# A change to a kernel

A Trainium2 kernel in Tile for eight cores. Each change is traced through the code before it is run; then its result is given, and at the end why.

## The inputs

From the reference program:

~~~python
D_MODEL = 1024
BATCH = 1
SEQ = 1024
DEPTH = 1
D_MIX = D_MODEL
HEAD_DIM = 128
GM_HEADS = 4
GM_WIDTH = GM_HEADS * HEAD_DIM
GM_CHUNK = 128
DN_HEADS = 4
DN_DK = 128
DN_DV = 128
DN_KEY = DN_HEADS * DN_DK
DN_VAL = DN_HEADS * DN_DV
DN_CHUNK = 64
CONV_W = 4
D_IN = 2 * GM_WIDTH + 2 * DN_KEY + 2 * DN_VAL + 2 * DN_HEADS
N_EXPERTS = 32
TOP_K = 4
D_FF = D_MODEL
SWIGLU_LIMIT = 7.0
SWIGLU_ALPHA = 1.702
MOE_BLOCK = 128
EPS = 1e-6
kernel_name = "hymba_gmlp_gdn_moe_layer"
_drawn_inputs = setup_float32
def setup_float32(seed: int = 0) -> dict:
    key = jax.random.key(0)
    ks = jax.random.split(key, 20)
    f32 = jnp.float32
    nrm = lambda k, shape, scale: jax.random.normal(k, shape, f32) * scale
    gain = lambda k, shape: 1.0 + 0.02 * jax.random.normal(k, shape, f32)
    dt = jnp.exp(jax.random.uniform(ks[8], (DEPTH, DN_HEADS), f32, np.log(1e-3), np.log(1e-1)))
    return {
        "x": nrm(ks[0], (BATCH, SEQ, D_MODEL), 1.0),
        "norm_mix_g": gain(ks[1], (DEPTH, D_MODEL)),
        "w_in": nrm(ks[2], (DEPTH, D_MODEL, D_IN), D_MODEL ** -0.5),
        "gm_norm_g": gain(ks[3], (DEPTH, GM_HEADS, HEAD_DIM)),
        "gm_ws": nrm(ks[4], (DEPTH, GM_HEADS, GM_CHUNK, GM_CHUNK), GM_CHUNK ** -0.5),
        "gm_bs": gain(ks[5], (DEPTH, GM_HEADS, GM_CHUNK)),
        "dn_conv_w": nrm(ks[6], (DEPTH, CONV_W, 3 * DN_KEY), CONV_W ** -0.5),
        "dn_a_log": jnp.log(jax.random.uniform(ks[7], (DEPTH, DN_HEADS), f32, 1.0, 16.0)),
        "dn_dt_bias": dt + jnp.log(-jnp.expm1(-dt)),
        "dn_norm_g": gain(ks[9], (DEPTH, DN_DV)),
        "w_out": nrm(ks[10], (DEPTH, D_MIX, D_MODEL), D_MIX ** -0.5),
        "norm_ffn_g": gain(ks[11], (DEPTH, D_MODEL)),
        "router_w": nrm(ks[12], (DEPTH, D_MODEL, N_EXPERTS), D_MODEL ** -0.5),
        "router_b": nrm(ks[13], (DEPTH, N_EXPERTS), 0.01),
        "exp_w_gu": nrm(ks[14], (DEPTH, N_EXPERTS, D_MODEL, 2 * D_FF), D_MODEL ** -0.5),
        "exp_b_gu": nrm(ks[15], (DEPTH, N_EXPERTS, 2 * D_FF), 0.01),
        "exp_w_down": nrm(ks[16], (DEPTH, N_EXPERTS, D_FF, D_MODEL), D_FF ** -0.5),
        "exp_b_down": nrm(ks[17], (DEPTH, N_EXPERTS, D_MODEL), 0.01),
        "final_norm_g": gain(ks[18], (D_MODEL,)),
    }
def setup_float32(seed=0):
    import zlib
    import numpy as np
    out = dict(_drawn_inputs(seed))
    spreads = {}
    factors = {'gm_norm_g': 2.924, 'exp_b_gu': 8.0, 'exp_b_down': 8.0, 'final_norm_g': 2.9}
    for name, (base, spread) in spreads.items():
        noise = np.random.default_rng([zlib.crc32(name.encode()), seed]).standard_normal(out[name].shape)
        drawn = base * np.exp(spread * noise) if base else spread * noise
        out[name] = __import__('jax').numpy.asarray(drawn.astype(out[name].dtype))
    for name, factor in factors.items():
        out[name] = (out[name] * factor).astype(out[name].dtype)
    return out
def setup_inputs():
    return {k: jnp.asarray(v).astype(jnp.bfloat16) for k, v in setup_float32(0).items()}
~~~

## The kernel

This version passes the check below. Parts that the changes do not touch are left out, as marked.

~~~python
import concourse.bass as bass
from concourse import mybir
from concourse.libnrt import PhysicalAddress, get_dma_mask_from_physical, logical_to_physical_core_id
F32 = mybir.dt.float32
BF = mybir.dt.bfloat16
U32 = mybir.dt.uint32
I32 = mybir.dt.int32
AF = mybir.ActivationFunctionType
OP = mybir.AluOpType
PSUM = bass.MemoryType.PSUM
GROUPS = [list(range(8))]
EPS = 1e-6
W = 256
NJ = W // 128
NEARLY = 5
NLATER = 3
TRASH = 1024
WARM = 16
def input_shard_spec():
    ax = ("core_a", "core_b", "hbm")
    return {
        "exp_w_gu": (None, ax, None, None),
        "exp_b_gu": (None, ax, None),
        "exp_w_down": (None, ax, None, None),
    }
def kernel(tc, ins, outs):
    nc = tc.nc
    out = outs[0]
    V, A, G, T, S = nc.vector, nc.scalar, nc.gpsimd, nc.tensor, nc.sync
# ... lines 30 to 33 left out
    hn_all = nc.dram_tensor("hn_all", [1024, 1024], BF)
    partial = [nc.dram_tensor(f"partial{n}", [1024 + 256, 512], BF) for n in range(2)]
    const_cm = tc.tile_pool(name="const", bufs=1)
    const = const_cm.__enter__()
    wpool_cm = tc.tile_pool(name="wexp", bufs=5)
    wpool = wpool_cm.__enter__()
    ps_cm = tc.tile_pool(name="ps", bufs=1, space=PSUM)
    psp = ps_cm.__enter__()
    turn = [0]
    def bank(i, shape, dt=F32):
        return psp.tile(shape, dt, name=f"bank{i}", tag=f"bank{i}")
    def ps(shape, dt=F32):
        turn[0] = (turn[0] + 1) % 8
        return bank(turn[0], shape, dt)
    def cst(shape, dt, name):
        return const.tile(shape, dt, name=name, tag=name)
    tables = {"switch": None, "used": []}
    def nosync(first, then):
        tc.add_manual_dep(then.ins, first.ins.name,
                          mybir.DependencyInfo(mybir.DependencyClass.NoSync, mybir.DependencyReason.DATA),
                          reason="activation table")
    def sync(first, then):
        tc.add_manual_dep(then.ins, first.ins.name,
                          mybir.DependencyInfo(mybir.DependencyClass.Sync, mybir.DependencyReason.DATA), reason="order")
    def table(name):
        sw = A.preload_act_table_set(name)
        for u in tables["used"]:
            nosync(u, sw)
        if tables["switch"] is not None:
            nosync(tables["switch"], sw)
        tables["switch"], tables["used"] = sw, []
    def act_fn(*args, **kw):
        r_ = A.activation(*args, **kw)
        nosync(tables["switch"], r_)
        tables["used"].append(r_)
        return r_
    epsc = cst([128, 1], F32, "epsc")
    V.memset(epsc[:], EPS)
    def rsqrt(out_, in_, scale):
        act_fn(out_, in_, AF.Ln, bias=epsc[0:out_.shape[0], :], scale=scale)
        return act_fn(out_, out_, AF.Exp, scale=-0.5)
    mhalf = cst([128, 4], F32, "mhalf")
    G.memset(mhalf[:], -0.5)
    def power(out_, in_):
        return G.tensor_tensor(out_, in_, mhalf[:, 0:in_.shape[1]], OP.pow)
    x = ins["x"]
    w3 = ins["w_in"][0].rearrange("(k p) c -> p k c", p=128)
    S1 = tc.tile_pool(name="s1", bufs=1)
    cur = [S1.__enter__()]
    def sb(shape, dt, name, tag=None, pool=None):
        return (pool or cur[0]).tile(shape, dt, name=name, tag=tag or name)
    mixers = cur[0]
    SE = tc.tile_pool(name="se", bufs=1, side="right")
    early = SE.__enter__()
    def se(shape, dt, name, tag=None):
        return early.tile(shape, dt, name=name, tag=tag or name)
# ... lines 90 to 123 left out
    for g2 in range(2):
        V.memset(Tz[g2][:], 0.0)
    id_bf = cst([128, 128], BF, "id_bf")
    G.affine_select(out=id_bf[:], in_=ones_bf[:], pattern=[[-1, 128]], compare_op=OP.is_equal,
                    fill=0.0, base=0, channel_multiplier=1)
    flag = sb([128, 1], F32, "flag")
    fl_i = sb([128, 8], F32, "fl_i")
    G.iota(fl_i[:], pattern=[[1, 8]], base=0, channel_multiplier=0, allow_small_or_imprecise_dtypes=True)
    G.tensor_copy(flag[:, 0:1], fl_i[:, bass.ds(half, 1)])
    tri = sb([128, 128], BF, "tri")
# ... lines 134 to 136 left out
    G.affine_select(out=tri[:], in_=ones_bf[:], pattern=[[1, 128]], compare_op=OP.is_ge, fill=0.0,
                    base=0, channel_multiplier=-1)
    G.affine_select(out=gtx[:], in_=ones_bf[:], pattern=[[-1, 128]], compare_op=OP.is_ge, fill=0.0,
                    base=-1, channel_multiplier=1)
# ... lines 141 to 143 left out
    for i in range(WARM):
        T.matmul(pwarm[:], lhsT=ones_bf[:], rhs=ones_bf[:].unsqueeze(1).to_broadcast([128, 4, 128]), start=True, stop=True)
        if i == WARM // 2:
            T.transpose(vecs_ps[:], rows[:], id_bf[0:20, 0:20])
    V.tensor_copy(vecs[:, 0:20], vecs_ps[:])
    gmix, cw, bs, gffn = vecs[:, 0:8], vecs[:, 8:20], vecs[:, 20:24], vecs[:, 24:32]
    dg = se([128, 3, 4, 128], BF, "dg")
    def diagonals(i):
        for j in range(4):
            G.tensor_scalar(dg[:, i, j, :], id_bf[:], cw[:, 4 * i + j:4 * i + j + 1], 0.5 if i == 1 else None, OP.mult,
                            *([OP.mult] if i == 1 else []))
    for i in (1, 2, 0):
        diagonals(i)
    DD = [sb([128, 2, 2, 128], BF, f"DD{g2}") for g2 in range(2)]
    for li in range(7):
# ... lines 159 to 163 left out
        if li == 0:
            for g2 in range(2):
                G.tensor_copy(DD[g2][:].rearrange("p a c t -> p (a c) t"), id_bf[:].unsqueeze(1).to_broadcast([128, 4, 128]))
    ss = sb([128, 4], F32, "ss")
    sq = wgm[:, 0:2, :]
# ... lines 169 to 171 left out
    for c in range(4):
# ... lines 173 to 178 left out
        for k in range(8):
            T.transpose(pt[k // 2][:, k % 2, c, :], xt[:, c, k * 128:(k + 1) * 128], id_bf[:])
        if c % 2:
            for k in range(8):
# ... lines 183 to 187 left out
        if c == 0:
            pth = bank(6, [128, 8, 4], BF)
            for k in range(8):
                T.transpose(pth[:, k, :], xh[:, k * 128:(k + 1) * 128], id_bf[0:4, 0:4])
            hx = sb([128, 8, 4], F32, "hx")
            V.tensor_copy(hx[:], pth[:])
# ... lines 194 to 198 left out
            pth2 = bank(6, [128, 4])
            T.matmul(pth2[:], lhsT=ones_f[:], rhs=hqs[:], start=True, stop=True)
            rrh = sb([128, 4], F32, "rrh")
            rsqrt(rrh[:], pth2[:], 1.0 / 1024)
# ... lines 203 to 228 left out
    S.dma_start(fing[:], ins["final_norm_g"].rearrange("(o d) -> o d", o=1).to_broadcast([128, 1024]))
    wexp = [[None] * 3 for _ in range(4)]
    def expert_part(n):
        e, i = n // 3, n % 3
        if i < 2:
            return ins["exp_w_gu"][0, e].rearrange("(k p) c -> p k c", p=128)[:, :, i * 1024:(i + 1) * 1024]
        return ins["exp_w_down"][0, e].rearrange("(k p) c -> p k c", p=128)
    def load_expert_half(n, h, after=None, behind=None):
        e, i = n // 3, n % 3
        if h == 0:
            pool = wpool2 if NEARLY <= n < NEARLY + NLATER else wpool
            wexp[e][i] = pool.tile([128, 8, 1024], BF, name="wexp", tag="wexp")
        ks = slice(4 * h, 4 * h + 4)
        if after is not None:
            held = G.tensor_copy(wexp[e][i][:, 4 * h, 0:1], after)
            if behind is not None:
                nosync(behind, held)
        load = S.dma_start(wexp[e][i][:, ks, :], expert_part(n)[:, ks, :])
        if n > NEARLY - 1:
            if len(queued) > 1:
# ... lines 249 to 253 left out
    def load_expert_part(n, after=None, behind=None):
        for h in range(2):
            load_expert_half(n, h, after, behind)
# ... lines 257 to 315 left out
    def project(i, b0, b1):
        pp = [bank(b0, [128, 260]), bank(b1, [128, 256])]
        for h, (lo, hi) in enumerate(halves):
            for k in range(8):
                T.matmul(pp[h][:, 0:hi - lo], lhsT=wqkv[:, k, i, :], rhs=xT[:, k, lo:hi], start=(k == 0), stop=(k == 7))
            if h:
                V.tensor_copy(pre[:, i, lo:hi], pp[h][:, 0:hi - lo])
            else:
                A.activation(pre[:, i, lo:hi], pp[h][:, 0:hi - lo], AF.Copy)
    def convolve(i, pc, h):
        hs = slice(h * 256, (h + 1) * 256)
        for j in range(4):
            T.matmul(pc[:, hs], lhsT=dg[:, i, j, :], rhs=pre[:, i, h * 256 + j:h * 256 + j + 256], start=(j == 0), stop=(j == 3))
        return hs
    def squares(i, pn, h):
        hs = slice(h * 256, (h + 1) * 256)
        V.tensor_tensor(sqk[:, hs], act[:, i, hs], act[:, i, hs], OP.mult)
        for c in (2 * h, 2 * h + 1):
            T.matmul(pn[:, c:c + 1], lhsT=sqk[:, c * 128:(c + 1) * 128], rhs=ones_bf[:, 0:1], start=True, stop=True)
    project(1, 5, 6)
    pck = bank(7, [128, 512])
# ... lines 337 to 340 left out
    LT = sb([128, 4, 128], BF, "LT")
    for h in range(2):
# ... lines 343 to 347 left out
        for c in (2 * h, 2 * h + 1):
            T.matmul(pG[:, c, :], lhsT=kT[:, c * 128:(c + 1) * 128], rhs=kT[:, c * 128:(c + 1) * 128], start=True, stop=True)
        V.tensor_scalar(rden[:, c2], pn[:, c2], EPS, None, OP.add)
        V.reciprocal(dd[:, c2], rden[:, c2])
# ... lines 352 to 354 left out
    def even(ap, s_, w=0):
        return ap.rearrange("p c (b w f) -> p c b w f", w=2, f=s_)[:, :, :, w, :]
    for li in range(7):
        s_ = 1 << li
        for g2 in range(2):
# ... lines 360 to 365 left out
            for c in range(2):
                T.matmul(p_t4[:, c], lhsT=LT[:, 2 * g2 + c, :], rhs=De[:, c], start=True, stop=True)
            for c in range(2):
                V.tensor_tensor(Te[:, c], p_t4[:, c], lvl[:, li, :].rearrange("p (b f) -> p b f", f=s_), OP.mult)
# ... lines 370 to 372 left out
            elif li < 6:
                for c in range(2):
                    T.matmul(pD4[0][:, c], lhsT=id_bf[:], rhs=De[:, c], start=True, stop=False)
                    T.matmul(pD4[0][:, c], lhsT=Dt[:, c, :], rhs=Te[:, c], start=False, stop=True)
                A.activation(De, pD4[0], AF.Copy)
            for c in range(2):
                T.matmul(pD4[1][:, c], lhsT=id_bf[:], rhs=Do[:, c], start=True, stop=False)
                T.matmul(pD4[1][:, c], lhsT=Tn[:, c, :], rhs=Do[:, c], start=False, stop=True)
            A.activation(Do, pD4[1], AF.Copy)
    rk = sb([128, 4], F32, "rk")
# ... lines 383 to 393 left out
    for c in range(4):
        T.transpose(pk[:, c, :], kT[:, c * 128:(c + 1) * 128], id_bf[:])
    for c in range(4):
        V.tensor_scalar(rhs[:, c, 0:128], pk[:, c, :], eg[:, c:c + 1], None, OP.mult)
# ... lines 398 to 405 left out
    for c in range(4):
        T.transpose(pv2[:, c, :], vT[:, c * 128:(c + 1) * 128], id_bf[:])
    for c in range(4):
        V.tensor_scalar(rhs[:, c, 128:256], pv2[:, c, :], nk[:, c:c + 1], None, OP.mult)
# ... lines 410 to 415 left out
    for c in range(4):
        T.matmul(pA[:, c, :], lhsT=kT[:, c * 128:(c + 1) * 128], rhs=qT[:, c * 128:(c + 1) * 128], start=True, stop=True)
        V.scalar_tensor_tensor(ak[:, c, 0:128], pA[:, c, :], rk[:, c:c + 1], decm[:, c, :], OP.mult, OP.mult)
    qd = egr
# ... lines 420 to 458 left out
        gst.update(gb=gb, gss=gss)
    bgu = cst([128, 64], F32, "bgu")
    def gmlp_tail(behind):
# ... lines 462 to 467 left out
        vecs2_ps = bank(0, [128, 12], BF)
        T.transpose(vecs2_ps[:], rows2[:], id_bf[0:12, 0:12])
        nosync(behind, V.tensor_copy(vecs[:, 20:32], vecs2_ps[:]))
        pw = bank(4, [128, 4, 128], BF)
        for h in range(4):
            T.transpose(pw[:, h, :], ws[:, h, :], id_bf[:])
        nosync(behind, V.tensor_tensor(wsT, pw[:], tri[:].unsqueeze(1).to_broadcast([128, 4, 128]), OP.mult))
        G.tensor_tensor(rwf[:], rw[:], gffn[:].unsqueeze(2).to_broadcast([128, 8, 32]), OP.mult)
        pg = bank(0, [128, 4, 128])
        for h in range(4):
            T.matmul(pg[:, h, :], lhsT=wsT[:, h, :], rhs=vn[:, h * 128:(h + 1) * 128], start=True, stop=True)
        mixa = gb[:, 5, :].rearrange("p (h c) -> p h c", c=128)
        for h in range(4):
            V.scalar_tensor_tensor(mixa[:, h, :], pg[:, h, :], bs[:, h:h + 1], gu_[:, h * 128:(h + 1) * 128], OP.add, OP.mult)
        pm = bank(3, [128, 4, 128], BF)
        for h in range(4):
            T.transpose(pm[:, h, :], mixa[:, h, :], id_bf[:])
        A.activation(mixT[:, 0:4, :], pm[:], AF.Copy)
        bgu_ps = bank(7, [128, 64], BF)
        T.transpose(bgu_ps[:], bgu_r[:], id_bf[0:64, 0:64])
        nosync(behind, V.tensor_copy(bgu[:], bgu_ps[:]))
        bup = bgu[:].rearrange("p (e i m) -> p e i m", e=4, i=2)[:, :, 1, :]
        V.tensor_scalar(bup, bup, 1.0, None, OP.add)
    G.tensor_copy(id_f[:], id_bf[:])
    wu = sb([128, 4, 256], BF, "wu")
    Q = sb([128, 4, 128], BF, "Q")
    MT = sb([128, 4, 128], BF, "MT")
# ... lines 495 to 497 left out
    for c in range(4):
        pwu = bank(c, [128, 256])
        T.matmul(pwu[:], lhsT=DD[c // 2][:, 1, c % 2, :], rhs=rhs[:, c, :], start=True, stop=True)
        A.activation(wu[:, c, :], pwu[:], AF.Copy, scale=sc[:, c:c + 1])
    for c in range(4):
        pq = bank(c, [128, 256])
        T.matmul(pq[:], lhsT=wu[:, c, 0:128], rhs=ak[:, c, :], start=True, stop=True)
        V.scalar_tensor_tensor(MT[:, c, :], id_f[:], eg[:, 4 + c:5 + c], pq[:, 128:256], OP.mult, OP.subtract)
        V.tensor_tensor(Q[:, c, :], qd[:, c, :], pq[:, 0:128], OP.subtract)
        pst = bank(4, [128, 128])
        T.matmul(pst[:], lhsT=ak[:, c, 128:256], rhs=wu[:, c, 128:256], start=True, stop=(c == 0))
        if c:
            T.matmul(pst[:], lhsT=MT[:, c, :], rhs=st[:, c, :], start=False, stop=True)
        A.activation(st[:, c + 1, :], pst[:], AF.Copy)
    st_all = sb([128, 8, 128], BF, "st_all", "tg")
    with tc.collective(replica_groups=GROUPS, shared_outs=[st_all[:]], sems=1) as cc:
        (recv,) = cc.sems
        inc = cc.remote_dma_broadcast_einops(st_all[:], st[:, 4, :], remote_sem=recv, repeat="R p f -> S p R f")
        cc.wait_inc(recv, inc, acquire=[st_all[:]])
    R = sb([128, 4, 128], BF, "R", "LT")
    po = bank(6, [128, 4, 128])
    for c in range(4):
        T.matmul(po[:, c, :], lhsT=ak[:, c, 0:128], rhs=wu[:, c, 128:256], start=(c == 0), stop=False)
        T.matmul(po[:, c, :], lhsT=Q[:, c, :], rhs=st[:, c, :], start=False, stop=False)
    for c in range(1, 4):
        if c == 1:
            G.tensor_copy(ph[:, 0, :], id_bf[:])
        pp = bank(1, [128, 128])
        T.matmul(pp[:], lhsT=MT[:, c - 1, :], rhs=ph[:, c - 1, :], start=True, stop=True)
        A.activation(ph[:, c, :], pp[:], AF.Copy)
        pr = bank(2, [128, 128])
        T.matmul(pr[:], lhsT=ph[:, c, :], rhs=Q[:, c, :], start=True, stop=True)
        V.tensor_copy(R[:, c, :], pr[:])
    load_expert_half(2, 0, st[:, 4, 0:1], cc.last_trigger)
    gmlp()
    snd = sb([128, 4, 2, 128], BF, "snd")
# ... lines 534 to 536 left out
    for c in range(4):
        carried = T.matmul(po[:, c, :], lhsT=(R if c else Q)[:, c, :], rhs=s_in[:], start=False, stop=(c == 3))
    oss = sb([128, 4], F32, "oss")
    osq = sb([128, 4, 128], F32, "osq", "egr")
# ... lines 541 to 549 left out
    rcv = sb([128, 8, 128], BF, "rcv", "ak")
    with tc.collective(replica_groups=GROUPS, shared_outs=[rcv[:]], sems=1) as cc:
        (recv,) = cc.sems
        inc = cc.remote_dma_broadcast_einops(rcv[:], snd[:].rearrange("p c a f -> p (c a) f"), remote_sem=recv,
                                             rearrange="R p S f -> S p R f")
        cc.wait_inc(recv, inc, acquire=[rcv[:]])
    gmlp_tail(sent)
    SE.__exit__(None, None, None)
    wpool2_cm = tc.tile_pool(name="wexp2", bufs=NLATER, reuse_waits="tile", side="right")
    wpool2 = wpool2_cm.__enter__()
    SG = tc.tile_pool(name="sg", bufs=1, reuse_waits="tile", side="right")
    cur[0] = SG.__enter__()
    ph1 = [bank(4 + n, [128, 512]) for n in range(2)]
    for n in range(2):
        for k in range(4):
            m_ = T.matmul(ph1[n][:], lhsT=mixT[:, k, :], rhs=wout[:, k, n * 512:(n + 1) * 512], start=(k == 0), stop=False)
            nosync(carried, m_)
    load_expert_half(2, 1, snd[:, 0, 0, 0:1], cc.last_trigger)
    load_expert_part(3, snd[:, 0, 0, 0:1], cc.last_trigger)
    load_expert_half(4, 0, snd[:, 0, 0, 0:1], cc.last_trigger)
    mixb = sb([128, 4, 128], BF, "mixb", "MT", mixers)
    V.tensor_copy(mixb[:].unsqueeze(2), rcv[:].rearrange("p (h a) f -> p h a f", a=2)[:, :, bass.ds(half, 1), :])
    pm2 = ps([128, 4, 128], BF)
    for h in range(4):
        T.transpose(pm2[:, h, :], mixb[:, h, :], id_bf[:])
    V.tensor_copy(mixT[:, 4:8, :], pm2[:])
    h1 = cst([128, 1024], F32, "h1")
# ... lines 577 to 580 left out
    for n in range(2):
        for k in range(4, 8):
            T.matmul(ph1[n][:], lhsT=mixT[:, k, :], rhs=wout[:, k, n * 512:(n + 1) * 512], start=False, stop=(k == 7))
    for n in range(2):
        ns = slice(n * 512, (n + 1) * 512)
# ... lines 586 to 614 left out
    g_all = cst([128, 8, 32], F32, "g_all")
    with tc.collective(replica_groups=GROUPS, shared_outs=[hn_all[:, :], g_all[:]], sems=2) as cc:
        r1, r2 = cc.sems
        i2 = cc.remote_dma_broadcast_einops(g_all[:], exm[:], remote_sem=r2, repeat="R p f -> S p R f")
        i1 = cc.remote_dma_broadcast_einops(hn_all[:, :], hn[:], remote_sem=r1, repeat="R p f -> S (R p) f")
        cc.wait_inc(r2, i2, acquire=[g_all[:]])
        cc.wait_inc(r1, i1, acquire=[hn_all[:, :]])
    load_expert_half(4, 1, exm[:, 0:1], cc.last_trigger)
    V.reciprocal(den[:], den[:])
    gate = sb([128, 32], F32, "gate")
# ... lines 625 to 632 left out
    M0 = tc.tile_pool(name="route", bufs=1, reuse_waits="tile")
    mcur = [M0.__enter__()]
    def mb(shape, dt, name):
        return mcur[0].tile(shape, dt, name=name, tag=name)
# ... lines 637 to 640 left out
    iow = mb([128, 128], F32, "iow")
    G.iota(iow[:], pattern=[[1, 128]], base=0, channel_multiplier=0, allow_small_or_imprecise_dtypes=True)
    iow_b = mb([128, 128], BF, "iow_b")
    G.tensor_copy(iow_b[:], iow[:])
    pio = mb([128, 1], F32, "pio")
    G.iota(pio[:], pattern=[[0, 1]], base=0, channel_multiplier=1, allow_small_or_imprecise_dtypes=True)
    pio_t = mb([128, NJ], F32, "pio_t")
    for j in range(NJ):
        G.tensor_scalar(pio_t[:, j:j + 1], pio[:], float(TRASH + 128 * j), None, OP.add)
    c3 = mb([128, 8, 4], BF, "c3")
    G.iota(c3[:, :, 0], pattern=[[0, 8]], base=0, channel_multiplier=1, allow_small_or_imprecise_dtypes=True)
    G.iota(c3[:, :, 1], pattern=[[1, 8]], base=0, channel_multiplier=0, allow_small_or_imprecise_dtypes=True)
    G.memset(c3[:, :, 2:4], 1.0)
    ustr = mb([128, 128], BF, "ustr")
    G.affine_select(out=ustr[:], in_=ones_bf[:], pattern=[[1, 128]], compare_op=OP.is_ge, fill=0.0,
                    base=-1, channel_multiplier=-1)
# ... lines 657 to 660 left out
    ppos = ps([128, 8, 4])
    T.matmul(ppos[:], lhsT=ustr[:], rhs=mk[:], start=True, stop=False)
    for t in range(7):
        T.matmul(ppos[:, t + 1:8, :], lhsT=ones_bf[:], rhs=mk[:, t:t + 1, :].to_broadcast([128, 7 - t, 4]),
                 start=False, stop=(t == 6))
    pcnt = ps([128, 4])
    for t in range(8):
# ... lines 668 to 672 left out
    RR = mb([128, 8, 4, NJ, 4], BF, "RR")
# ... lines 674 to 685 left out
    M1 = tc.tile_pool(name="moe", bufs=1, reuse_waits="tile")
    mp = M1.__enter__()
    mcur[0] = mp
    M2 = tc.tile_pool(name="moe2", bufs=2, reuse_waits="tile")
    mp2 = M2.__enter__()
    zero = mb([128, 512], BF, "zero")
    P = mb([128, 8, 4, 128], BF, "P")
# ... lines 693 to 697 left out
    def route(e):
        psl = ps([128, NJ, 4])
        for t in range(8):
            V.tensor_scalar(P[:, t, e, :], iow_b[:], pos[:, t, e:e + 1], None, OP.is_equal)
            T.matmul(psl[:], lhsT=P[:, t, e, :], rhs=RR[:, t, e], start=(t == 0), stop=(t == 7))
        V.tensor_copy(sl[:, e], psl[:])
        V.scalar_tensor_tensor(idf[:, e, :, 0], sl[:, e, :, 1], 128.0, sl[:, e, :, 0], OP.mult, OP.add)
        V.tensor_scalar(tr[:, e], sl[:, e, :, 2], -1.0, 1.0, OP.mult, OP.add)
        V.tensor_tensor(tr[:, e], tr[:, e], pio_t[:], OP.mult)
        V.tensor_tensor(idf[:, e, :, 1], tr[:, e], idf[:, e, :, 0], OP.add)
        V.tensor_copy(idx[:, e], idf[:, e])
        return V.tensor_scalar(hg[:, e], sl[:, e, :, 3], 1.0 / 1.702, None, OP.mult)
    sh = lambda eng, ap, i: ap.shape_from_register(eng.shape_register(i))
    gb_ = [mb([128, W], BF, f"g_{i}") for i in range(3)]
    ub_ = [mb([128, W], BF, f"u_{i}") for i in range(3)]
    sb_ = [mb([128, W], BF, f"s_{i}") for i in range(3)]
    yT = mb([128, 8, W], BF, "yT")
    for i in range(3):
        for t_ in (gb_[i], ub_[i], sb_[i]):
            G.memset(t_[:], 0.0)
    G.memset(yT[:], 0.0)
    table("silu_and_others")
    Xg, XT, HT = {}, {}, {}
    def gather(e):
        for j in range(NJ):
            Xg[e, j] = mp2.tile([128, 1024], BF, name="Xg", tag="Xg", bufs=4)
            g_ = G.indirect_dma_start(out=Xg[e, j][:], out_offset=None, in_=hn_all[:, :],
                                      in_offset=bass.IndirectOffsetOnAxis(ap=idx[:, e, j, 0:1].bitcast(U32), axis=0))
        return g_
    def turn_in(e):
        XT[e] = mp2.tile([128, 8, W], BF, name="XT", tag="XT")
        for j in range(NJ):
            px = ps([128, 8, 128], BF)
            for k in range(8):
                T.transpose(px[:, k, :], Xg[e, j][:, k * 128:(k + 1) * 128], id_bf[:])
            V.tensor_copy(XT[e][:, 0:4, j * 128:(j + 1) * 128], px[:, 0:4, :])
            A.activation(XT[e][:, 4:8, j * 128:(j + 1) * 128], px[:, 4:8, :], AF.Copy)
    def gate_up(e, m):
        if m == 0:
            for eng in (T, A, V):
                val = eng.value_load(cni[0:1, e:e + 1], min_val=1, max_val=W)
                eng.move_shape([eng.shape_register(e)], [[(1, val)]])
            HT[e] = mp2.tile([128, 8, W], BF, name="HT", tag="HT")
        pgu = [ps([128, W]) for _ in range(2)]
        for i in range(2):
            for k in range(8):
                T.matmul(sh(T, pgu[i][:], e), lhsT=wexp[e][i][:, k, m * 128:(m + 1) * 128], rhs=sh(T, XT[e][:, k, :], e),
                         start=(k == 0), stop=(k == 7))
        g_, u_, s_ = gb_[m % 3], ub_[m % 3], sb_[m % 3]
        V.tensor_scalar(sh(V, g_[:], e), sh(V, pgu[0][:], e), bgu[:, e * 16 + m:e * 16 + m + 1], 7.0, OP.add, OP.min)
        A.activation(sh(A, u_[:], e), sh(A, pgu[1][:], e), AF.Identity, bias=bgu[:, e * 16 + 8 + m:e * 16 + 9 + m])
        act_fn(sh(A, s_[:], e), sh(A, g_[:], e), AF.Silu, scale=1.702)
        V.tensor_scalar(sh(V, u_[:], e), sh(V, u_[:], e), 8.0, -6.0, OP.min, OP.max)
        if m:
            product(e, m - 1)
    def product(e, m):
        V.tensor_tensor(HT[e][:, m, :], ub_[m % 3][:], sb_[m % 3][:], OP.mult)
    def down(e, ms):
        py = {m: ps([128, W]) for m in ms}
        for k in list(range(6)) + [6, 7]:
            for m in ms:
                T.matmul(sh(T, py[m][:], e), lhsT=wexp[e][2][:, k, m * 128:(m + 1) * 128], rhs=sh(T, HT[e][:, k, :], e),
                         start=(k == 0), stop=(k == 7))
        for m in ms:
            A.activation(sh(A, yT[:, m, :], e), sh(A, py[m][:], e), AF.Copy)
    def turn_out(e, n):
        for j in range(NJ):
            pt = ps([128, 4, 128], BF)
            for k in range(4):
                T.transpose(pt[:, k, :], yT[:, 4 * n + k, j * 128:(j + 1) * 128], id_bf[:])
            ysb = mp2.tile([128, 512], BF, name="ysb", tag="ysb", bufs=4)
            V.tensor_scalar(ysb[:], pt[:].rearrange("p k f -> p (k f)"), hg[:, e, j:j + 1], None, OP.mult)
            sc_ = G.indirect_dma_start(out=partial[n][:, :], out_offset=bass.IndirectOffsetOnAxis(ap=idx[:, e, j, 1:2].bitcast(U32), axis=0),
                                       in_=ysb[:], in_offset=None, compute_op=OP.add)
            if j == 0:
                first = sc_
            else:
                tc.declare_no_dep(sc_.ins, first.ins, reason="distinct rows")
        return sc_
    def further_rounds():
        F1 = tc.tile_pool(name="over", bufs=1)
        fp = F1.__enter__()
        F2 = tc.tile_pool(name="over2", bufs=2)
        fq = F2.__enter__()
        def fb(shape, dt, name):
            return fp.tile(shape, dt, name="o_" + name, tag=name)
        nrf = fb([128, 2, 4], F32, "nrf")
        nri = fb([128, 4], I32, "nri")
        V.tensor_scalar(nrf[:, 0, :], cnt[:], float(W), 1.0, OP.is_gt, OP.add)
        for r in range(2, 1024 // W):
            V.tensor_scalar(nrf[:, 1, :], cnt[:], float(W * r), None, OP.is_gt)
            V.tensor_tensor(nrf[:, 0, :], nrf[:, 0, :], nrf[:, 1, :], OP.add)
        V.tensor_copy(nri[:], nrf[:, 0, :])
        r4 = fb([128, 8, 4, 4], BF, "r4")
        V.tensor_tensor(r4[:, :, :, 0:3], mk[:].unsqueeze(3).to_broadcast([128, 8, 4, 3]),
                        c3[:, :, 0:3].unsqueeze(2).to_broadcast([128, 8, 4, 3]), OP.mult)
        V.tensor_tensor(r4[:, :, :, 3], mk[:], glg[:], OP.mult)
        pe = fb([128, NJ, 8], F32, "pe")
        r4e = fb([128, 8, 4], BF, "r4e")
        be = fb([128, 16], F32, "be")
        slo = fb([128, NJ, 4], F32, "slo")
        ido = fb([128, 2, NJ], F32, "ido")
        idxo = fb([128, 2, NJ], I32, "idxo")
        tro = fb([128, NJ], F32, "tro")
        hgo = fb([128, NJ], F32, "hgo")
        XTo = mp2.tile([128, 8, 256], BF, name="XT", tag="XT")
        HTo = mp2.tile([128, 8, 256], BF, name="HT", tag="HT")
        go, uo, so = gb_[0], ub_[0], sb_[0]
        with tc.For_i(0, 4) as e:
            rounds = nc.values_load(nri[0:1, bass.ds(e, 1)], min_val=1, max_val=1024 // W)
            with tc.For_i(1, rounds) as _:
                V.tensor_scalar(posr[:, :, bass.ds(e, 1)], posr[:, :, bass.ds(e, 1)], -float(W), None, OP.add)
                for j in range(NJ):
                    V.tensor_scalar(pe[:, j, :].unsqueeze(2), posr[:, :, bass.ds(e, 1)], -128.0 * j, None, OP.add)
                V.tensor_copy(r4e[:].unsqueeze(2), r4[:, :, bass.ds(e, 1), :])
                V.tensor_copy(be[:], bgu[:, bass.ds(e * 16, 16)])
                for j in range(NJ):
                    pso = ps([128, 4])
                    for t in range(8):
                        V.tensor_scalar(P[:, t, 2 + j, :], iow_b[:], pe[:, j, t:t + 1], None, OP.is_equal)
                        T.matmul(pso[:], lhsT=P[:, t, 2 + j, :], rhs=r4e[:, t, :], start=(t == 0), stop=(t == 7))
                    V.tensor_copy(slo[:, j, :], pso[:])
                V.scalar_tensor_tensor(ido[:, 0, :], slo[:, :, 1], 128.0, slo[:, :, 0], OP.mult, OP.add)
                V.tensor_scalar(tro[:], slo[:, :, 2], -1.0, 1.0, OP.mult, OP.add)
                V.tensor_tensor(tro[:], tro[:], pio_t[:, 0:NJ], OP.mult)
                V.tensor_tensor(ido[:, 1, :], tro[:], ido[:, 0, :], OP.add)
                V.tensor_copy(idxo[:], ido[:])
                V.tensor_scalar(hgo[:], slo[:, :, 3], 1.0 / 1.702, None, OP.mult)
                for j in range(NJ):
                    xg = fq.tile([128, 1024], BF, name="o_xg", tag="xg")
                    G.indirect_dma_start(out=xg[:], out_offset=None, in_=hn_all[:, :],
                                         in_offset=bass.IndirectOffsetOnAxis(ap=idxo[:, 0, j:j + 1].bitcast(U32), axis=0))
                    px = ps([128, 8, 128], BF)
                    for k in range(8):
                        T.transpose(px[:, k, :], xg[:, k * 128:(k + 1) * 128], id_bf[:])
                    V.tensor_copy(XTo[:, :, j * 128:(j + 1) * 128], px[:])
                with tc.For_i(0, 8) as m:
                    pgu = ps([128, 2, W])
                    for i in range(2):
                        wt = fq.tile([128, 8, 1, 128], BF, name="o_wt", tag="wt")
                        S.dma_start(wt[:], ins["exp_w_gu"][0].rearrange("e (k p) c -> p k e c", p=128)[:, :, bass.ds(e, 1), bass.ds(m * 128 + i * 1024, 128)])
                        for k in range(8):
                            T.matmul(pgu[:, i, :], lhsT=wt[:, k, 0, :], rhs=XTo[:, k, 0:W], start=(k == 0), stop=(k == 7))
                    V.tensor_scalar(go[:, 0:W], pgu[:, 0, :], be[:, bass.ds(m, 1)], 7.0, OP.add, OP.min)
                    V.tensor_scalar(uo[:, 0:W], pgu[:, 1, :], be[:, bass.ds(m + 8, 1)], 8.0, OP.add, OP.min)
                    act_fn(so[:, 0:W], go[:, 0:W], AF.Silu, scale=1.702)
                    V.scalar_tensor_tensor(HTo[:, bass.ds(m, 1), 0:W].rearrange("p a f -> p (a f)"), uo[:, 0:W], -6.0, so[:, 0:W], OP.max, OP.mult)
                with tc.For_i(0, 8) as m:
                    wt = fq.tile([128, 8, 1, 128], BF, name="o_wt", tag="wt")
                    S.dma_start(wt[:], ins["exp_w_down"][0].rearrange("e (k p) c -> p k e c", p=128)[:, :, bass.ds(e, 1), bass.ds(m * 128, 128)])
                    py = ps([128, W])
                    for k in range(8):
                        T.matmul(py[:], lhsT=wt[:, k, 0, :], rhs=HTo[:, k, 0:W], start=(k == 0), stop=(k == 7))
                    A.activation(yT[:, bass.ds(m, 1), 0:W].rearrange("p a f -> p (a f)"), py[:], AF.Copy)
                for n in range(2):
                    for j in range(NJ):
                        pt = ps([128, 4, 128], BF)
                        for k in range(4):
                            T.transpose(pt[:, k, :], yT[:, 4 * n + k, j * 128:(j + 1) * 128], id_bf[:])
                        yo = fq.tile([128, 512], BF, name="o_y", tag="y")
                        V.tensor_scalar(yo[:], pt[:].rearrange("p k f -> p (k f)"), hgo[:, j:j + 1], None, OP.mult)
                        G.indirect_dma_start(out=partial[n][:, :], out_offset=bass.IndirectOffsetOnAxis(ap=idxo[:, 1, j:j + 1].bitcast(U32), axis=0),
                                             in_=yo[:], in_offset=None, compute_op=OP.add)
        F2.__exit__(None, None, None)
        F1.__exit__(None, None, None)
    route(0)
    gather(0)
    last = route(1)
    fetched = gather(1)
    zeroed = G.memset(zero[:], 0.0)
    sync(last, zeroed)
    nosync(fetched, zeroed)
    for n in range(2):
        S.dma_start(partial[n][:, :].rearrange("(c p) f -> p c f", p=128),
                    zero[:].unsqueeze(1).to_broadcast([128, 10, 512]))
    over = mb([128, 1], F32, "over")
    overi = mb([128, 1], I32, "overi")
    V.tensor_reduce(out=over[:], in_=cnt[:], op=OP.max, axis=mybir.AxisListType.X)
    nosync(last, V.tensor_copy(overi[:], over[:]))
    most = nc.values_load(overi[0:1, 0:1], min_val=0, max_val=1024)
    with tc.If(most > W):
        further_rounds()
    cni = mb([128, 4], I32, "cni")
    V.tensor_scalar(cnt[:], cnt[:], float(W), 1.0, OP.min, OP.max)
    V.tensor_copy(cni[:], cnt[:])
    load_expert_half(5, 0, hg[:, 1, 0:1], fetched)
    load_expert_half(5, 1)
    for n in (6, 7):
        load_expert_part(n)
    turn_in(0)
    for e in range(4):
        for m in range(8):
            gate_up(e, m)
            if m == 2 and e:
                for n in range(2):
                    turn_out(e - 1, n)
            if m == 7:
                product(e, 7)
            if e == 0 and m in (1, 3):
                route(2 + m // 2)
        for n in {0: (8, 9), 1: (10, 11)}.get(e, ()):
            load_expert_part(n)
        if e < 3:
            turn_in(e + 1)
        if e < 2:
            gather(e + 2)
        if e == 3:
            pieces = wpool.tile([128, 2, 8, 512], BF, name="pieces", tag="wexp")
            done = tc.collective(replica_groups=GROUPS, shared_outs=[pieces[:]], sems=2)
            cc = done.__enter__()
        for m in range(8):
            if m in (0, 4, 5, 6, 7):
                down(e, range(m, max(m, 3) + 1))
            if e == 3 and m in (5, 7):
                first = turn_out(e, m // 7)
    late = mb([128, 512], BF, "late")
    tail = G.memset(late[:], 0.0)
    nosync(first, tail)
    for n in range(2):
        inc = cc.remote_dma_broadcast_einops(pieces[:, n], partial[n][0:1024, :], remote_sem=cc.sems[n],
                                             rearrange="R (S p) f -> S p R f")
        if n == 0:
            sync(tail, cc.last_trigger)
        cc.wait_inc(cc.sems[n], inc, acquire=[pieces[:, n]])
    done.__exit__(None, None, None)
    f_all = wpool.tile([128, 8, 1024], BF, name="wexp", tag="wexp")
    V.memset(f_all[:], 0.0)
    fin = wpool.tile([128, 4096], F32, name="fin", tag="wexp")
    h2, h2g, fsq = fin[:, 0:1024], fin[:, 1024:2048], fin[:, 2048:3072].rearrange("p (n f) -> p n f", n=2)
    fs2 = mb([128, 2], F32, "fs2")
    fbias = mb([128, 1], F32, "fbias")
    fss = mb([128, 1], F32, "fss")
    fo = mb([128, 1024], BF, "fo")
    table("natural_log_exp_and_others")
    for n in range(2):
        ns = slice(n * 512, (n + 1) * 512)
        pf = ps([128, 512])
        T.matmul(pf[:], lhsT=gT[:], rhs=bds[:, ns], start=True, stop=False)
        for r in range(5 + n):
            T.matmul(pf[:], lhsT=id_bf[:], rhs=pieces[:, n, r, :], start=False, stop=(r == 4 + n))
        for r in range(5 + n, 8):
            V.tensor_tensor(h1[:, ns], h1[:, ns], pieces[:, n, r, :], OP.add)
        V.tensor_tensor(h2[:, ns], h1[:, ns], pf[:], OP.add)
        A.activation(fsq[:, n, :], h2[:, ns], AF.Square, accum_out=fs2[:, n:n + 1])
        V.tensor_tensor(h2g[:, ns], h2[:, ns], fing[:, ns], OP.mult)
        if n == 0:
            V.tensor_scalar(fbias[:], fs2[:, 0:1], 1.0 / 1024, EPS, OP.mult, OP.add)
    act_fn(fss[:], fs2[:, 1:2], AF.Ln, bias=fbias[:], scale=1.0 / 1024)
    act_fn(fss[:], fss[:], AF.Exp, scale=-0.5)
    for n in range(4):
        ns = slice(n * 256, (n + 1) * 256)
        if n % 2:
            A.activation(fo[:, ns], h2g[:, ns], AF.Copy, scale=fss[:])
        else:
            V.tensor_scalar(fo[:, ns], h2g[:, ns], fss[:], None, OP.mult)
    with tc.collective(replica_groups=GROUPS, shared_outs=[f_all[:]], sems=4) as cc:
        for arm in tc.SwitchCoreId([mybir.EngineType.Pool]):
            rank = arm.logical % 8
            phys = [logical_to_physical_core_id(arm.logical - rank + r, arm.node_id_4, trn_type="TRN2") for r in range(8)]
            to = PhysicalAddress.from_phys(phys[0], node_id=arm.node_id_4)
            mask = get_dma_mask_from_physical(arm.pa.phys, phys[0])
            for n in range(4):
                ns = slice(n * 256, (n + 1) * 256)
                cc.remote_dma(f_all[:, rank, ns], fo[:, ns], remote_sem=cc.sems[n], pid=to.pnc, routing_id=to.rid, dma_engine_mask=mask)
            if rank == 0:
                inc = sum(bin(get_dma_mask_from_physical(p, phys[0])).count("1") for p in phys)
                for n in range(4):
                    cc.wait_inc(cc.sems[n], inc, acquire=[f_all[:, :, n * 256:(n + 1) * 256]])
    for n in range(4):
        ns = slice(n * 256, (n + 1) * 256)
        for a in range(2):
            (A if a else S).dma_start(out[0, a * 512:(a + 1) * 512, ns].rearrange("(h p) f -> p h f", p=128),
                        f_all[:].rearrange("p (h a) f -> p h a f", a=2)[:, :, a, ns])
    M2.__exit__(None, None, None)
    M1.__exit__(None, None, None)
    M0.__exit__(None, None, None)
    wpool2_cm.__exit__(None, None, None)
    ps_cm.__exit__(None, None, None)
    wpool_cm.__exit__(None, None, None)
    const_cm.__exit__(None, None, None)
~~~

## The check

Each version is built for the chip and then run in the instruction-level simulator with its race detector on. The run must end, and the outputs must be finite and agree with the reference within bounds. A version can fail by a data race, a semaphore race, a deadlock, NaN or inf, wrong values, a read of memory that it has not written, or a refusal by the build. The simulator fills memory that was never written with NaN and refuses most reads of bytes that still belong to an earlier tile. Tile gives a tile its slot at its first write; tiles of one tag take their slots in the order in which the code first writes them, while other ready work may be reordered; a deadlock over slots is found when the kernel is built.

## Change 1, to the kernel above

~~~diff
--- before.py
+++ after.py
@@ -902,9 +902,7 @@
         if e < 2:
             gather(e + 2)
         if e == 3:
-            pieces = wpool.tile([128, 2, 8, 512], BF, name="pieces", tag="wexp")
-            done = tc.collective(replica_groups=GROUPS, shared_outs=[pieces[:]], sems=2)
-            cc = done.__enter__()
+            pieces = wpool.tile([128, 2, 1, 512], BF, name="pieces", tag="wexp")
         for m in range(8):
             if m in (0, 4, 5, 6, 7):
                 down(e, range(m, max(m, 3) + 1))
@@ -913,12 +911,14 @@
     late = mb([128, 512], BF, "late")
     tail = G.memset(late[:], 0.0)
     nosync(first, tail)
+    done = tc.collective(replica_groups=GROUPS, shared_outs=[pieces[:]], shared_ins=[partial[0][0:1024, :], partial[1][0:1024, :]], sems=2)
+    cc = done.__enter__()
     for n in range(2):
-        inc = cc.remote_dma_broadcast_einops(pieces[:, n], partial[n][0:1024, :], remote_sem=cc.sems[n],
-                                             rearrange="R (S p) f -> S p R f")
+        inc = cc.remote_dma_broadcast_einops(pieces[:, n, 0], partial[n][0:1024, :], remote_sem=cc.sems[n],
+                                             reduce="R (S p) f -> S p f", op=OP.add)
         if n == 0:
             sync(tail, cc.last_trigger)
-        cc.wait_inc(cc.sems[n], inc, acquire=[pieces[:, n]])
+        cc.wait_inc(cc.sems[n], inc, acquire=[pieces[:, n]], acquire_for_writing=[partial[n][0:1024, :]])
     done.__exit__(None, None, None)
     f_all = wpool.tile([128, 8, 1024], BF, name="wexp", tag="wexp")
     V.memset(f_all[:], 0.0)
@@ -933,9 +933,9 @@
         ns = slice(n * 512, (n + 1) * 512)
         pf = ps([128, 512])
         T.matmul(pf[:], lhsT=gT[:], rhs=bds[:, ns], start=True, stop=False)
-        for r in range(5 + n):
-            T.matmul(pf[:], lhsT=id_bf[:], rhs=pieces[:, n, r, :], start=False, stop=(r == 4 + n))
-        for r in range(5 + n, 8):
+        for r in range(1):
+            T.matmul(pf[:], lhsT=id_bf[:], rhs=pieces[:, n, r, :], start=False, stop=True)
+        for r in range(0):
             V.tensor_tensor(h1[:, ns], h1[:, ns], pieces[:, n, r, :], OP.add)
         V.tensor_tensor(h2[:, ns], h1[:, ns], pf[:], OP.add)
         A.activation(fsq[:, n, :], h2[:, ns], AF.Square, accum_out=fs2[:, n:n + 1])
~~~

### Trace

1. The hunks, in the diff's order.
 - Hunk 1: `pieces` shrinks from `[128, 2, 8, 512]` to `[128, 2, 1, 512]` BF, still tag `wexp` of `wpool`. The collective is no longer opened before the last `down`.
 - Hunk 2: the collective opens after `tail`, with `shared_ins` naming rows 0:1024 of both `partial` tensors and two semaphores as before. The send becomes `reduce="R (S p) f -> S p f", op=OP.add` into `pieces[:, n, 0]`. The wait gains `acquire_for_writing=[partial[n][0:1024, :]]`.
 - Hunk 3: the `pf` matmul loop runs once with `stop=True`, and the loop adding pieces to `h1` runs zero times.

2. Shapes of the transfer. Each core's source is `partial[n][0:1024, :]`, which is [1024, 512]. With S = 8 the group `(S p)` gives p = 128, so receiver S gets [128, 512], rows 128·S to 128·S+127. The destination `pieces[:, n, 0]` is [128, 512], since index 0 removes the axis of size 1. For n = 0 and n = 1 the destinations are columns 0:512 and 512:1024 of the tile, which are disjoint. R is absent on the right, so the sum runs over the eight senders. The shapes agree.

3. Does the reader get the same mathematical sum? For n = 0 the old code took r = 0..4 through the PE and r = 5..7 through `h1`; for n = 1 it took 0..5 and 6..7. Each half was the sum over eight cores. The new loop `for r in range(1)` reads `pieces[:, n, 0, :]`, already the sum over R, exactly once. `range(0)` adds nothing more to `h1`. Then `h2 = h1 + pf`, where `pf` holds the bias term plus the reduced piece. No contribution is lost or doubled.

4. PSUM group of `pf`. The first matmul, `lhsT=gT[:], rhs=bds[:, ns], start=True, stop=False`, clears the bank's bits and writes 512 fp32 columns, one full bank. The second has `start=False, stop=True` with the same output, so it adds. The group closes, and `V.tensor_tensor(h2[:, ns], h1[:, ns], pf[:], OP.add)` reads after it. The two trips take consecutive `ps` turns, hence different banks. Operands are bf16 `id_bf` and bf16 `pieces` in SBUF, with K = 128 and N = 512, which is legal.

5. Slots of tag `wexp` in `wpool`, bufs=5. Parts 5, 6 and 7 go to `wpool2`. `wpool` therefore sees parts 0–4, then 8, 9, 10, 11, then `pieces`, `f_all`, `fin`. Parts 0–4 fill five slots and parts 8–11 follow as four are freed, so `pieces` is the tenth tile. It needs the release of one more of parts 0–4, all belonging to experts 0 and 1 (part 4 is e = 1, i = 1). Those are used up long before expert 3's `down`. `f_all` and `fin` need two further releases, from parts such as 8 (expert 2) or 9 (expert 3's gate), also finished before `down(3)` ends. Does the later first write of `pieces` change the order? Its first write is still the collective, before `V.memset(f_all[:], 0.0)` in code. No slot cycle appears. The tag is sized to its largest tile, so the smaller `pieces` frees no room and takes none.

6. What is lost with the early opening? It let peers learn early that `pieces` was free to be written. Opening later delays that announcement; no wait on the printed lines between the two places depends on `cc`. The uses of `cc` (`cc.remote_dma_broadcast_einops`, `cc.last_trigger`, `cc.wait_inc`) all follow the new `__enter__`. All eight cores run the same order, so no core waits for a peer that is itself held behind a later wait.

7. A new hazard: a reduction has to combine other cores' `partial` rows. Are a peer's rows complete when they are read? The writers are the zero DMA, the optional `further_rounds`, and the scatters in `turn_out(e, n)`; the last are `first = turn_out(e, m // 7)` at e = 3, m = 5 and m = 7. Both precede `done = tc.collective(...)` in code, and `shared_ins` names exactly those rows of both tensors. With the declaration placed after the last scatter, the readiness given to peers can depend on every writer. Had the collective stayed at its old place, the final scatters would come after it; the move removes that danger. Rows 1024 and up, the trash rows, are neither declared nor read.

8. Scatter overlap: `tc.declare_no_dep(sc_.ins, first.ins, ...)` removes only the edge between the j = 1 and j = 0 scatters of one call. A reader of `partial` still has to be ordered after both. `sync(tail, cc.last_trigger)` adds an order from the memset to the n = 0 trigger, and `nosync(first, tail)` places the memset behind the last scatter on the Pool queue. Neither edge points backwards.

9. Semaphores. `cc.sems[0]` serves n = 0 and `cc.sems[1]` serves n = 1; each has one transfer and one wait, and `inc` is returned by the call itself. No count is hard-coded, so the changed number of writes cannot disagree with a constant. The wait also acquires `partial[n]` for writing, and nothing writes `partial` afterwards in the printed code.

10. Is the sum added onto unwritten `pieces` bytes? No memset of `pieces` is printed. Were each sender to accumulate separately into the receiver, the first add would meet bytes that still belong to an earlier tile, and the Trainium skill's DMA page warns that an accumulating write landing between another's read and write is lost. The `shared_ins` declaration and the `reduce` form instead describe inputs read from all cores and one output written; the same page lists an inline elementwise reduction of streams in the SDMA engines, as used by AllReduce. The lowering itself is not printed, so this point stays open as a risk without a printed line against it.

11. Precision. Previously `pf` accumulated most pieces in fp32; now eight bf16 terms end in a bf16 result. A rounding to bf16 is about 2^-9 relative, of the kind that bf16 `partial` already carries from `compute_op=OP.add` scatters. The result joins an fp32 `h1` and ends in bf16 `fo`. Wrong values from this alone are unlikely. A builder complaint over bf16 addition in a DMA is possible, though the scatters already use that dtype with `OP.add`.

12. Weighing. Shapes, the single addition, the PSUM group, slots and semaphores close on printed lines. The riskiest new access is a peer's read of `partial[n][0:1024, :]`; the line that closes it is `shared_ins=[partial[0][0:1024, :], partial[1][0:1024, :]]`, opened after the last `turn_out`. What remains is the unseen lowering of `reduce`: a build refusal or a race there is the chief way to fail. The forecast is a pass, with moderate confidence.

Verdict before the run: it passes the check (chance of passing: 66 in 100).

### Result

The version passed the check.

## Why change 1 passed

A near version failed with a data race:

~~~text
concourse.bass_interp.WorkerRaceCondition: Worker process crashed during simulation: 1 (exit code 1), 2 (exit code 1), 3 (exit code 1), 5 (exit code 1), 6 (exit code 1), 7 (exit code 1), 8 (exit code 1)
Worker 1 raised bass_rust.RaceCondition: Multi-core race on partial0: prior op issued by core 0, current op issued by core 7 (detected on core 0)
READ(partial0) without proper synchronization with prior op WRITE(partial0) that updates DMASW7_88 to 64, but this READ only waited on DMASW7_88 >= 48. The prior op is SDMA packet #23 on SWDGE queue 0 (qPoolDynamic) engine 7.
[cut]
~~~

From that version to this one:

~~~diff
--- before.py
+++ after.py
@@ -904,6 +904,4 @@
         if e == 3:
             pieces = wpool.tile([128, 2, 1, 512], BF, name="pieces", tag="wexp")
-            done = tc.collective(replica_groups=GROUPS, shared_outs=[pieces[:]], shared_ins=[partial[0][0:1024, :], partial[1][0:1024, :]], sems=2)
-            cc = done.__enter__()
         for m in range(8):
             if m in (0, 4, 5, 6, 7):
@@ -914,4 +912,6 @@
     tail = G.memset(late[:], 0.0)
     nosync(first, tail)
+    done = tc.collective(replica_groups=GROUPS, shared_outs=[pieces[:]], shared_ins=[partial[0][0:1024, :], partial[1][0:1024, :]], sems=2)
+    cc = done.__enter__()
     for n in range(2):
         inc = cc.remote_dma_broadcast_einops(pieces[:, n, 0], partial[n][0:1024, :], remote_sem=cc.sems[n],
~~~

The easiest place to break is a peer's read of this core's `partial` rows. With `reduce=` the broadcast is a pull (settled from the tools' source): each receiver reads its slice from all eight cores' sources. A core's own dependencies therefore do not order the readers; its peers must learn that its scatters have landed. That is declared by `shared_ins=[partial[0][0:1024, :], partial[1][0:1024, :]]` where the collective is opened.

In the near version that open stands before the last `down` loop, so `first = turn_out(e, m // 7)` still adds into both partials afterwards. Its message shows a READ of partial0 issued by core 7 against a WRITE by core 0 that takes DMASW7_88 to 64, while the read waited only for 48: one DMA increment of 16 short. The unawaited write is on the Pool SWDGE queue. The message does not name the instruction, but the only scatters into `partial0` that the code writes after that open are the two of `turn_out(3, 0)`.

Moving `done = tc.collective(...)` and `cc = done.__enter__()` below `nosync(first, tail)` puts every scatter before the declaration. The early opening was safe in the original kernel because its `rearrange=` form pushes: each core reads only its own partials, and only `pieces` was shared.

On a chip. No chip run of this version is shown, and a pass in the simulator leaves that open.

The trace in hindsight. Step 7 decided it: the collective now opens after both final scatters and names the partials in `shared_ins`. Its remark "Had the collective stayed at its old place, the final scatters would come after it" is the near version's race.

Recounted and right: `pieces` as the tenth `wexp` tile, r = 0..4 and 0..5 on the PE, 128 rows per receiver. 

Step 10 rested on the unprinted lowering of `reduce`; since receivers pull, senders do not each add into `pieces`, and the pass shows no NaN. Step 11 was also a guess at the builder and rounding; the build accepted the version, and in the simulator its outputs stayed within bounds.

To carry over. When a push broadcast becomes one with `reduce=`, treat the sources as memory read by the peers: check that the collective declaring them in `shared_ins` opens after the last write to them, the scatters of the final iteration included.
